# Two gated FFNs around an S5 and SSD mixer, with norms

A Trainium2 kernel in Tile, and a series of changes to it. Each change is traced through the code, then its result is given.

`dense` walks weight tiles over column blocks, by default three of 352 tokens, adds three float32r matmuls per K step into one PSUM bank per block, and hands the finished bank to an `evac` callback. Every K step ends in `tick`, which issues deferred steps from two background FIFO queues, queue 0 before queue 1, each step after its gap in ticks; `flush(q)` issues the rest of one queue. The mixer's main stream runs the projections `xbc` and `zed` per group, staging the rows of `xbc` in `raw` and `cacc` and sending results to the DRAM tiles `dC` and `dZ`, while queue 0 runs the S5 and then the SSD steps of the previous group and queue 1 runs the convolution taps. `mix_out` reloads the SSD output `dO` into the same two buffers, splits it into high and low parts and projects it into the residual `x`. Accesses to one tile are synchronised in the order in which the code issues them, so the issue order of the deferred steps decides what each read sees.

## The kernel

This version passes the check below. Parts that the changes do not touch are left out, as marked.

~~~python
from collections import deque
from contextlib import ExitStack
import numpy as np
import concourse.bass as bass
import concourse.tile as tile
from concourse import mybir
F32 = mybir.dt.float32
F32R = mybir.dt.float32r
I32 = mybir.dt.int32
AF = mybir.ActivationFunctionType
ALU = mybir.AluOpType
PSUM = bass.MemoryType.PSUM
DRAM = bass.MemoryType.DRAM
T = 1056
TP = 1024
BW = 352
BLOCKS = [(0, BW), (BW, BW), (2 * BW, BW)]
KD = 8
NH = 22
G4 = 4
NG5 = 32
NPAIR = 16
EPS = 1e-6
RND = 12582912.0
ADD, SUB, MUL = ALU.add, ALU.subtract, ALU.mult
class Slots:
    def __init__(self, pool, n, shape, dt, name):
        self.free = [pool.tile(shape, dt, name=f"{name}{i}") for i in range(n)]
    def get(self):
        return self.free.pop(0)
    def put(self, *t):
        self.free.extend(t)
class Build:
# ... lines 34 to 37 left out
    def tt(self, out, x, y, op, eng=None):
        (eng or self.nc.vector).tensor_tensor(out, x, y, op=op)
# ... lines 40 to 47 left out
    def act(self, out, x, f, **k):
        self.nc.scalar.activation(out, x, f, **k)
# ... lines 50 to 58 left out
    def tick(self):
        for q in range(2):
            self.since[q] += 1
            while self.bg[q] and self.since[q] >= self.bg[q][0][0]:
                _, fn = self.bg[q].popleft()
                self.since[q] = 0
                fn()
    def flush(self, q=0):
        while self.bg[q]:
            self.bg[q].popleft()[1]()
        self.since[q] = 0
# ... lines 70 to 99 left out
    def w_next(self):
        i = self.wi
        self.wi += 1
        self.w_pump()
        return i, self.wt[i]
    def w_done(self, i):
        self.wsp_free.put(*self.wt.pop(i))
    def dense(self, w, base, rhs, evac, kmajor=False, blocks=BLOCKS, M=128, step=None):
        nc = self.nc
        wh, wl = w
        K = len(rhs)
        step = M if step is None else step
        ps = {}
        def unit(k, b):
            c0, n = blocks[b]
            if k == 0:
                ps[b] = self.bank()
            p = ps[b][0:M, 0:n]
            kc = slice(base + k * step, base + k * step + M)
            xh, xl = rhs[k][0][:, c0:c0 + n], rhs[k][1][:, c0:c0 + n]
            nc.tensor.matmul(p, wh[:, kc], xh, start=(k == 0), stop=False)
            nc.tensor.matmul(p, wh[:, kc], xl, start=False, stop=False)
            nc.tensor.matmul(p, wl[:, kc], xh, start=False, stop=(k == K - 1))
            if k == K - 1:
                evac(b, c0, n, p)
            self.tick()
        if kmajor:
            for k in range(K):
                for b in range(len(blocks)):
                    unit(k, b)
        else:
            for b in range(len(blocks)):
                for k in range(K):
                    unit(k, b)
# ... lines 134 to 144 left out
    def rs_col(self, sums, n, y):
        nc = self.nc
        ps = self.abank()
        for c in range(9):
            m = min(128, T - c * 128)
            nc.tensor.matmul(ps[0:m, c:c + 1], sums[:, c * 128:c * 128 + m], self.ones[:, 0:1], start=True, stop=True)
        v, t = self.rv, self.rt
        nc.vector.memset(v, 1.0)
        self.ts(v[:, 0:8], ps[:, 0:8], 1.0 / n, MUL, EPS, ADD)
        self.ts(v[0:32, 8:9], ps[0:32, 8:9], 1.0 / n, MUL, EPS, ADD)
        self.act(t, v, AF.Sqrt)
        nc.vector.reciprocal(y, t)
        for _ in range(2):
            self.tt(t, y, y, MUL)
            self.tt(t, t, v, MUL)
            self.ts(t, t, -0.5, MUL, 1.5, ADD)
            self.tt(y, y, t, MUL)
    def rs_row(self, y, d):
        nc = self.nc
        ps = self.abank()
        nc.tensor.transpose(ps[0:9, 0:128], y, self.ident)
        nc.vector.tensor_copy(self.rr, ps[0:9, 0:128])
        nc.sync.dma_start(d, self.rr)
    def rs_load(self, d, dst):
        row = d.rearrange("a b -> (a b)")[0:T].rearrange("(o t) -> o t", o=1)
        self.nc.sync.dma_start(dst, row.broadcast_to([128, T]))
    def rs_steps(self, n, y, d, dst, gap0=14):
        self.later(gap0, lambda: self.rs_col(self.acc, n, y))
        self.later(3, lambda: self.rs_row(y, d))
        if dst is not None:
            self.later(0, lambda: self.rs_load(d, dst))
    def ffn(self, first, fin=None, last=None):
        nc = self.nc
        H = {}
        def gate_up(h):
            G = self.G
            i, w = self.w_next()
            def ev_gate(b, c0, n, p):
                c = slice(c0, c0 + n)
                g = self.tmp()
                self.tt(g[:, 0:n], p, self.rs[:, c], MUL)
                self.act(G[:, c], g[:, 0:n], AF.Silu)
                self.tt(G[:, c], G[:, c], self.rs[:, c], MUL, nc.gpsimd)
            self.dense(w, 0, self.xn, ev_gate, kmajor=(h == 0))
            self.w_done(i)
            i, w = self.w_next()
            hh, hl = self.H.get(), self.H.get()
            def ev_up(b, c0, n, p):
                c = slice(c0, c0 + n)
                g = self.tmp()
                self.tt(g[:, 0:n], p, G[:, c], MUL)
                self.act(hh[:, c], g[:, 0:n], AF.Copy)
                self.tt(hl[:, c], g[:, 0:n], hh[:, c].bitcast(F32), SUB)
            self.dense(w, 0, self.xn, ev_up)
            self.w_done(i)
            H[h] = (hh, hl)
        def down(hs):
            rhs = [H[h] for h in hs]
            for q in range(2):
                i, w = self.w_next()
                for mm in range(4):
                    m = q * 4 + mm
                    def ev(b, c0, n, p, m=m):
                        x = self.x[m][:, c0:c0 + n]
                        self.stt(x, p, 0.5, x, MUL, ADD)
                    self.dense(w, mm * 256, rhs, ev)
                    if fin and hs[-1] == NH - 1:
                        fin(m)
                self.w_done(i)
            for h in hs:
                self.H.put(*H.pop(h))
        for n in range(NH // 2):
            gate_up(2 * n)
            if n == 0 and first:
                first()
            if n:
                down([2 * n - 2, 2 * n - 1])
            gate_up(2 * n + 1)
        if last:
            last([H[NH - 2], H[NH - 1]])
        else:
            down([NH - 2, NH - 1])
    def tmp(self):
        t = self.tb.popleft()
        self.tb.append(t)
        return t
    def ffn_pool(self, st):
        P = st.enter_context(self.tc.tile_pool(name="ffn", bufs=1))
        self.H = Slots(P, 6, [128, T], F32R, "h")
        self.G = P.tile([128, T], F32, name="G")
        self.sq = P.tile([128, T], F32, name="sq")
        return P
    def build(self):
        tc, nc, a, o = self.tc, self.nc, self.a, self.o
        with ExitStack() as st:
            st.enter_context(tc.manual_schedule())
            P = st.enter_context(tc.tile_pool(name="all", bufs=1))
            self.D = st.enter_context(tc.tile_pool(name="dram", bufs=1, space=DRAM))
            pp = st.enter_context(tc.tile_pool(name="pp", bufs=1, space=PSUM))
            banks = [pp.tile([128, 512], F32, name=f"b{i}") for i in range(8)]
            self.ring, self.aring = deque(banks[0:6]), deque(banks[6:8])
            self.banks = banks
            xn = Slots(P, 16, [128, T], F32R, "xn")
            self.xn = [(xn.get(), xn.get()) for _ in range(KD)]
            self.x = [P.tile([128, T], F32, name=f"x{k}") for k in range(KD)]
            self.rs = P.tile([128, T], F32, name="rs")
            self.acc = P.tile([128, T], F32, name="acc")
            self.wraw_free = Slots(P, 2, [128, 1024], F32, "wr")
            self.wsp_free = Slots(P, 6, [128, 1024], F32R, "ws")
            self.tb = deque([P.tile([128, 384], F32, name=f"tb{i}") for i in range(4)])
            self.ident = P.tile([128, 128], F32, name="ident")
            self.ones = P.tile([128, 128], F32, name="ones")
            self.nrm = P.tile([128, 4, 8], F32, name="nrm")
            self.rv, self.rt = P.tile([128, 9], F32, name="rv"), P.tile([128, 9], F32, name="rt")
            self.ry, self.rr = P.tile([128, 9], F32, name="ry"), P.tile([9, 128], F32, name="rr")
            self.rsd = [self.D.tile([9, 128], F32, name=f"rsd{i}") for i in range(7)]
            self.r8, self.a4 = P.tile([128, NPAIR], F32, name="r8"), P.tile([128, 2, NPAIR], F32, name="a4")
            self.wseq, self.wd, self.wp, self.wi, self.wraw, self.wt = self.weights(), 0, 0, 0, {}, {}
            nc.scalar.dma_start(self.nrm, a["nrm"])
            for k in range(KD):
                nc.scalar.dma_start(self.x[k], a["x"][:, k, :])
            nc.vector.memset(self.ones, 1.0)
            nc.gpsimd.affine_select(self.ident, self.ones, pattern=[[-1, 128]], compare_op=ALU.is_equal, fill=0.0,
                                    base=0, channel_multiplier=1)
            with ExitStack() as ph:
                F = self.ffn_pool(ph)
                self.w_pump()
                for k in range(KD):
                    self.norm_tile(k, self.nrm[:, 0], self.sq)
                self.rs_steps(1024, self.ry, self.rsd[0], self.rs)
                self.ffn(lambda: self.s5_prep(F), lambda m: self.norm_tile(m, self.nrm[:, 1], self.sq))
                self.flush()
            self.mixer()
            with ExitStack() as ph:
                self.ffn_pool(ph)
                self.rs_steps(1024, self.ry, self.rsd[6], self.rs)
                self.ffn(None, None, self.final)
    def final(self, rhs):
        nc = self.nc
        ws = [self.w_next() for _ in range(2)]
        pend = []
        def finish(b):
            c0, n = BLOCKS[b]
            c = slice(c0, c0 + n)
            ps = self.abank()
            nc.tensor.matmul(ps[:, 0:n], self.ones, self.acc[:, c], start=True, stop=True)
            v, y, t = self.acc[:, c], self.rs[:, c], self.tmp()[:, 0:n]
            self.ts(v, ps[:, 0:n], 1.0 / 1024, MUL, EPS, ADD)
            self.act(y, v, AF.Abs_reciprocal_sqrt)
            for _ in range(2):
                self.tt(t, y, y, MUL)
                self.tt(t, t, v, MUL)
                self.ts(t, t, -0.5, MUL, 1.5, ADD)
                self.tt(y, y, t, MUL)
            for m in range(KD):
                x = self.x[m][:, c]
                self.tt(x, x, y, MUL, nc.gpsimd if m % 3 == 2 else nc.vector)
                nc.sync.dma_start(self.o["y"][:, m, c], x)
        for b in range(3):
            c0, n = BLOCKS[b]
            c = slice(c0, c0 + n)
            for m in range(KD):
                def ev(_, c0, n, p, m=m):
                    x = self.x[m][:, c]
                    self.stt(x, p, 0.5, x, MUL, ADD)
                    t = self.acc[:, c] if m == 0 else self.tmp()[:, 0:n]
                    self.act(t, x, AF.Square)
                    if m:
                        self.tt(self.acc[:, c], self.acc[:, c], t, ADD, nc.gpsimd)
                    self.act(x, x, AF.Copy, scale=self.nrm[:, 3, m:m + 1])
                self.dense(ws[m // 4][1], (m % 4) * 256, rhs, ev, blocks=[BLOCKS[b]])
            pend.append(b)
            if b:
                finish(pend.pop(0))
        finish(pend.pop(0))
        for i, _ in ws:
            self.w_done(i)
    def weights(self):
        a = self.a
        def ffn(f):
            gu, dn = a["gu" + f], a["dn" + f]
            s = []
            for n in range(NH // 2):
                s += [gu[2 * n, 0], gu[2 * n, 1]]
                if n:
                    s += [dn[n - 1, 0], dn[n - 1, 1]]
                s += [gu[2 * n + 1, 0], gu[2 * n + 1, 1]]
            return s + [dn[NH // 2 - 1, 0], dn[NH // 2 - 1, 1]]
# ... lines 333 to 339 left out
    def s5_prep(self, F):
        nc, a, D = self.nc, self.a, self.D
        L = self.later
        f = lambda name, *s, dt=F32: F.tile([128, *s], dt, name=name)
# ... lines 344 to 346 left out
        dsk = F.tile([16, NG5], F32, name="dsk")
# ... lines 348 to 354 left out
        kt = F.tile([16, 4, 240], F32, name="kt")
        kd = F.tile([16, 4, 16], F32, name="kd")
        e8 = f("e8", 2, NPAIR)
        tab = f("tab", 2, 2, 128)
        self.dV = D.tile([128, NPAIR, 2, 128], F32, name="dV")
        self.dW = D.tile([128, NPAIR, 2, 128], F32, name="dW")
        self.dT = D.tile([128, NG5, 128], F32, name="dT")
        self.dTab = D.tile([128, NPAIR, 2, 128], F32, name="dTab")
        tt, ts, stt = self.tt, self.ts, self.stt
        V = {}
# ... lines 365 to 383 left out
        self.i32 = f("i32", 16, dt=I32)
        def load():
            nc.sync.dma_start(par, a["s5p"])
            nc.sync.dma_start(dsk, a["s5d"])
            nc.gpsimd.memset(kt, 0.0)
# ... lines 389 to 471 left out
        def coef():
# ... lines 473 to 489 left out
            R, I = (t[:, :, None].broadcast_to(sh) for t in (fr, fi))
# ... lines 491 to 508 left out
        def kern(sl):
            ps = [self.abank(), self.abank()]
            for i in range(2):
                for e in range(2):
                    r = slice(64 * e, 64 * e + 64)
                    out = ps[e][0:16, 128 * i:128 * i + 128]
                    for n, (b, v) in enumerate(((bbr, vr), (bbi, vi))):
                        nc.tensor.matmul(out, b[r, 2 * sl + i], v[r, i, 0:8].rearrange("p n h -> p (n h)"),
                                         start=(n == 0), stop=(n == 1))
# ... lines 518 to 520 left out
            sh = [16, 4, 16]
            tt(kd, self.ident[0:16, None, 0:16].broadcast_to(sh), dsk[:, 4 * sl:4 * sl + 4, None].broadcast_to(sh), MUL)
            tt(kt[:, :, 112:128], kt[:, :, 112:128], kd, ADD)
            for s in range(8):
                nc.sync.dma_start(self.dT[16 * s:16 * s + 16, 4 * sl:4 * sl + 4], kt[:, :, 16 * s:16 * s + 128])
        def doubleus(sl):
            s2 = slice(2 * sl, 2 * sl + 2)
            sh = [128, 2, 8, 16]
            v = lambda t: t[:, s2, None, :].broadcast_to(sh)
            aR, aI = (t[:, s2, 0:8, None].broadcast_to(sh) for t in (pwr, pwi))
            q = lambda t: t[:, 0:256].rearrange("p (g n h) -> p g n h", g=2, n=8)
            self.cmul(wr, wi, v(bbr), v(bbi), aR, aI, q(t1), q(t2))
        def turn(sl):
            ps = self.abank()
            for i in range(2):
                for j, t in enumerate((wr, wi)):
                    nc.tensor.transpose(ps[:, (2 * i + j) * 128:(2 * i + j + 1) * 128],
                                        t[:, i].rearrange("p n h -> p (n h)"), self.ident)
            self.act(we.rearrange("p i j c -> p (i j c)"), ps, AF.Copy)
            nc.sync.dma_start(self.dW[:, 2 * sl:2 * sl + 2], we)
        def table(sl, part):
# ... lines 542 to 546 left out
            for n in ((1, 2, 4, 8, 16), (32, 64))[part]:
                sh = [128, 2, n]
                u1, u2 = (t[:, 0:2 * n].rearrange("p (g n) -> p g n", n=n) for t in (t1, t2))
                bR, bI = (t[:, :, n - 1:n].broadcast_to(sh) for t in (c, s))
                self.cmul(c[:, :, n:2 * n], s[:, :, n:2 * n], c[:, :, 0:n], s[:, :, 0:n], bR, bI, u1, u2)
            if part == 1:
                u1, u2 = (t[:, 0:256].rearrange("p (g n) -> p g n", g=2) for t in (t1, t2))
                self.unit(c, s, u1, u2)
                nc.sync.dma_start(self.dTab[:, s2], tab)
        L(6, load)
        for fn in (mag, angle, quadrant, powers, coef):
            L(16, fn)
# ... lines 559 to 561 left out
            for part in range(2):
                L(12, lambda sl=sl, part=part: table(sl, part))
    def unit(self, c, s, u1, u2):
        self.tt(u1, c, c, MUL)
        self.tt(u2, s, s, MUL)
        self.tt(u1, u1, u2, ADD)
        self.ts(u1, u1, -0.5, MUL, 1.5, ADD)
        self.tt(c, c, u1, MUL)
        self.tt(s, s, u1, MUL)
    def mixer(self):
        tc, nc, a, o, D = self.tc, self.nc, self.a, self.o, self.D
        L = self.later
        self.ring, self.aring = deque(self.banks[0:4]), deque(self.banks[4:8])
        self.dU = D.tile([128, NG5, 144], F32, name="dU")
        self.dY = D.tile([512, 8, 136], F32, name="dY")
        self.dC = D.tile([4, 5, 128, T], F32, name="dC")
        self.dZ = D.tile([4, 3, 128, T], F32, name="dZ")
        self.dO = D.tile([4, 3, 128, T], F32, name="dO")
        self.dA = D.tile([9, 24, 128], F32, name="dA")
        with ExitStack() as st:
            M = st.enter_context(tc.tile_pool(name="m1", bufs=1))
            f = lambda name, *s: M.tile([128, *s], F32, name=name)
            self.raw, self.cacc, self.csm = f("raw", 1152), f("cacc", 1083), f("csm", 32)
            cw, cb_ = f("cw", 20, 4), f("cb", 20)
            self.hist = deque(f(f"hist{i}", 8, 3) for i in range(2))
            self.cst = deque(f(f"cst{i}", 9, 3) for i in range(2))
            self.bglu, self.wn, self.dcol = f("bglu", 4), f("wn", 12), f("dcol", 12)
            self.dt, self.acum, self.dtd = f("dt", 9, 24), f("acum", 9, 24), f("dtd", 9, 24)
            self.cd, self.cds = f("cd", 8, 24), f("cds", 8, 24)
            self.cmask = f("cmask", 128)
            self.smask = M.tile([32, 32], F32, name="smask")
            self.bmask = M.tile([96, 8], F32, name="bmask")
            for t, n in ((cw, "cw"), (cb_, "cb"), (self.bglu, "bglu"), (self.wn, "wn"), (self.dcol, "dcol")):
                nc.sync.dma_start(t, a[n])
            nc.gpsimd.memset(self.raw, 0.0)
            def xbc(g, j):
                ti = 5 * g + j
                i, w = self.w_next()
                raw, ca = self.raw, self.cacc
                rb = raw[:, 1027:1083].rearrange("p (b q) -> p b q", q=7)
                hist, cst = self.hist[0], self.cst[0]
                self.hist.rotate(1)
                self.cst.rotate(1)
                nc.sync.dma_start(hist, a["hist"][:, ti])
                def ev(b, c0, n, p):
                    m = min(n, TP - c0)
                    self.tt(raw[:, 3 + c0:3 + c0 + m], p[:, 0:m], self.rs[:, c0:c0 + m], MUL)
                    if m < n:
                        v = lambda t: t.rearrange("p (b q) -> p b q", q=4)
                        self.tt(rb[:, :, 3:7], v(p[:, m:n]), v(self.rs[:, TP:T]), MUL)
                        nc.gpsimd.tensor_copy(rb[:, :, 0:3], hist)
                self.dense(w, 0, self.xn, ev)
                self.w_done(i)
                self.act(ca[:, 0:1080], raw[:, 0:1080], AF.Identity, scale=cw[:, ti, 0:1], bias=cb_[:, ti:ti + 1])
                def tap(k):
                    self.stt(ca[:, 0:1080], raw[:, k:1080 + k], cw[:, ti, k:k + 1], ca[:, 0:1080], MUL, ADD)
                def state():
                    nc.gpsimd.tensor_copy(cst[:, 0], raw[:, 1024:1027])
                    nc.gpsimd.tensor_copy(cst[:, 1:9], rb[:, :, 4:7])
                def out():
                    self.act(ca[:, 0:TP], ca[:, 0:TP], AF.Silu)
                    self.act(self.csm.rearrange("p (b l) -> p b l", l=4),
                             ca[:, 1027:1083].rearrange("p (b q) -> p b q", q=7)[:, :, 0:4], AF.Silu)
                    nc.scalar.dma_start(self.dC[g, j, :, 0:TP], ca[:, 0:TP])
                    nc.scalar.dma_start(self.dC[g, j, :, TP:T], self.csm)
                    nc.scalar.dma_start(o["conv"][:, ti], cst)
                L(1, lambda: (tap(1), state()), 1)
                L(2, lambda: tap(2), 1)
                L(2, lambda: tap(3), 1)
                L(2, out, 1)
            def zed(g, j):
                i, w = self.w_next()
                def ev(b, c0, n, p):
                    t = self.tmp()[:, 0:n]
                    self.tt(t, p, self.rs[:, c0:c0 + n], MUL)
                    self.act(t, t, AF.Silu)
                    nc.scalar.dma_start(self.dZ[g, j, :, c0:c0 + n], t)
                self.dense(w, 0, self.xn, ev)
                self.w_done(i)
            def group(g):
                for j in range(5):
                    xbc(g, j)
                if g == 3:
                    self.flush(1)
                    for j, t in enumerate((self.raw[:, 0:T], self.cacc[:, 0:T])):
                        nc.sync.dma_start(t, self.dO[0, j])
                for j in range(3):
                    zed(g, j)
            with ExitStack() as s5:
                S = s5.enter_context(tc.tile_pool(name="s5", bufs=1))
                us = self.raw.rearrange("p (s c) -> p s c", s=8)
                self.rs_steps(1024, self.ry, self.rsd[1], self.rs)
                for ft in range(4):
                    i, w = self.w_next()
                    def ev(b, c0, n, p):
                        m = min(n, TP - c0)
                        v = lambda t: t.rearrange("p (j s) -> p s j", s=8)
                        self.tt(us[:, :, 8 + c0 // 8:8 + (c0 + m) // 8], v(p[:, 0:m]), v(self.rs[:, c0:c0 + m]), MUL)
                        if m < n:
                            v = lambda t: t.rearrange("p (b l) -> p l b", l=4)
                            self.tt(us[:, 0:4, 0:8], v(p[:, m:n]), v(self.rs[:, TP:T]), MUL)
                            nc.gpsimd.tensor_copy(us[:, 4:8, 136:144], us[:, 0:4, 0:8])
                    self.dense(w, 0, self.xn, ev, kmajor=(ft == 0))
                    self.w_done(i)
                    for s in range(8):
                        d = self.dU[(7 - s) * 16:(8 - s) * 16, 8 * ft:8 * ft + 8].rearrange("h g c -> g h c")
                        nc.sync.dma_start(d, us[:, s])
                i, w = self.w_next()
                dtT = self.cacc
                def ev(b, c0, n, p):
                    nc.vector.tensor_copy(dtT[0:24, c0:c0 + n], p)
                self.dense(w, 0, self.xn, ev, M=24)
                self.w_done(i)
                nc.gpsimd.memset(self.raw[:, 0:3], 0.0)
                self.ssd_prep(S, dtT)
                self.s5_steps(S)
                group(0)
                self.flush()
            with ExitStack() as sd:
                S = sd.enter_context(tc.tile_pool(name="ssd", bufs=1))
                self.ssd_tiles(S)
                for g in range(1, 4):
                    self.ssd_steps(g - 1)
                    group(g)
                self.ssd_steps(3)
                for fn in self.tail:
                    L(8, fn)
                self.mix_out()
    def ssd_prep(self, S, dtT):
        nc, a, L = self.nc, self.a, self.later
        f = lambda name, *s: S.tile([128, *s], F32, name=name)
# ... lines 693 to 695 left out
        bsame = S.tile([32, 32], F32, name="bsame")
        trib = S.tile([32, 32], F32, name="trib")
        lam = S.tile([32, 8, 24], F32, name="lam")
        big = S.tile([24, T], F32, name="acT")
        fl = lambda t: t.rearrange("p c h -> p (c h)")
        dt, acum, dtd = self.dt, self.acum, self.dtd
        def first():
            nc.sync.dma_start(row, a["dtrow"].broadcast_to([128, 48]))
            ge, g = ALU.is_ge, nc.gpsimd
            g.affine_select(tri, self.ones, pattern=[[1, 128]], compare_op=ge, fill=0.0, base=0, channel_multiplier=-1)
            self.ts(self.cmask, tri, -1.0, ADD, 1e30, MUL)
# ... lines 707 to 714 left out
        def turn():
# ... lines 716 to 720 left out
            self.tt(x[:, 0:8], ps[:, 0:192].rearrange("p (c h) -> p c h", h=24),
                    self.ry[:, 0:8, None].broadcast_to([128, 8, 24]), MUL)
            self.ts(x[0:32, 8], ps[0:32, 192:216], self.ry[0:32, 8:9], MUL)
            self.tt(x, x, row[:, None, 0:24].broadcast_to([128, 9, 24]), ADD)
            self.stt(fl(t), fl(x), -1.0, fl(x), MUL, ALU.max)
            self.act(e, t, AF.Exp, scale=-1.0)
# ... lines 727 to 774 left out
    def s5_steps(self, S):
        nc, L, a, o = self.nc, self.later, self.a, self.o
        f = lambda name, *s: S.tile([128, *s], F32, name=name)
# ... lines 778 to 820 left out
        def rot(sl):
# ... lines 822 to 824 left out
            for X, x, y, op in ((Sr, zr, zi, SUB), (Si, zi, zr, ADD)):
# ... lines 826 to 829 left out
                self.tt(sp[:, j, s2], p1[:, :, 127], p2[:, :, 127], op)
                nc.gpsimd.tensor_copy(X[:, :, 0:8], s0[:, j, s2])
            if sl + 1 < 8:
                load_turn(sl + 1)
        def out(sl):
            q = sl % 2
            ps = [self.abank(), self.abank()]
            for i in range(2):
                for e in range(2):
                    p = ps[e][:, 136 * i:136 * i + 136]
                    r = slice(64 * e, 64 * e + 64)
                    nc.tensor.matmul(p, t5[:, 2 * i + e], u[q][:, 2 * i + e, 0:136], start=True, stop=False)
                    nc.tensor.matmul(p, v5[r, i, 0], Sr[r, i], start=False, stop=False)
                    nc.tensor.matmul(p, v5[r, i, 1], Si[r, i], start=False, stop=True)
            for e in range(2):
                self.act(ysb.rearrange("p (i e) c -> p i e c", e=2)[:, :, e], ps[e][:, 0:272].rearrange("p (i c) -> p i c", i=2),
                         AF.Copy)
            for i in range(4):
                h = 64 * sl + 16 * i
                nc.scalar.dma_start(self.dY[h:h + 16].rearrange("h t c -> t h c"), ysb[:, i])
            if sl + 1 < 8:
                load_out(sl + 1)
            if sl + 2 < 8:
                load_in(sl + 2)
        def start():
            nc.sync.dma_start(s0, a["s0"])
            nc.gpsimd.memset(coef, 0.0)
            nc.gpsimd.memset(Sr[:, :, 8:9], 0.0)
            nc.gpsimd.memset(Si[:, :, 8:9], 0.0)
            load_in(0)
            load_in(1)
            load_turn(0)
            load_out(0)
        def fin():
            nc.sync.dma_start(o["s5p"], sp)
            sh = [128, NPAIR, 8]
            t1, t2 = (t.rearrange("p g c -> p (g c)")[:, 0:128].rearrange("p (g b) -> p g b", b=8) for t in (p1, p2))
            ar, ai = (self.a4[:, j, :, None].broadcast_to(sh) for j in range(2))
            for j, (x, y, op) in enumerate(((s0[:, 0], s0[:, 1], SUB), (s0[:, 1], s0[:, 0], ADD))):
                self.tt(t1, x, ar, MUL)
                self.tt(t2, y, ai, MUL)
# ... lines 871 to 877 left out
            if sl:
                L(6, lambda sl=sl: out(sl - 1))
            if sl < 8:
                L(6, lambda sl=sl: rot(sl))
        L(2, fin)
    def ssd_tiles(self, S):
        f = lambda name, *s: S.tile([128, *s], F32, name=name)
        self.abc = f("abc", 6, 128)
        self.xb = deque(f(f"xb{i}", 5, 128) for i in range(3))
        self.zg = deque(f(f"zg{i}", 3, 128) for i in range(2))
        self.prod = deque((f(f"dec{i}", 6, 128), f(f"ce{i}", 6, 128), f(f"xd{i}", 384), f(f"xds{i}", 384), f(f"bt{i}", 128))
                          for i in range(2))
        self.hT, self.yf = f("hT", 384), f("yf", 3, 128)
        self.h0 = deque(f(f"h0{i}", 384) for i in range(3))
        self.ces, self.ys, self.xs, self.zs = f("ces", 6, 32), f("ys", 3, 32), f("xsm", 3, 32), f("zsm", 3, 32)
        self.bst = S.tile([96, 128], F32R, name="bst")
        self.bm = [S.tile([96, 128], F32R, name=f"bm{i}") for i in range(2)]
        self.xst = S.tile([96, 384], F32R, name="xst")
        self.tail = []
    def ssd_steps(self, g):
        nc, L, o = self.nc, self.later, self.o
        h6 = slice(6 * g, 6 * g + 6)
        cur = {}
        v6 = lambda t: t[:, 0:384].rearrange("p (r q) -> p r q", q=64)
        def load(c):
            n = 32 if c == 8 else 128
            cs = slice(128 * c, 128 * c + n)
            x = self.xb[0]
            self.xb.rotate(-1)
            nc.sync.dma_start(x[:, :, 0:n], self.dC[g, :, :, cs].rearrange("j p c -> p j c"))
            nc.sync.dma_start(self.abc[:, :, 0:n], self.dA[c:c + 1, h6, 0:n].broadcast_to([128, 6, n]))
            cur[c] = (x,)
        def load_z(c):
            n = 32 if c == 8 else 128
            z = self.zs if c == 8 else self.zg[0]
            if c < 8:
                self.zg.rotate(1)
            nc.sync.dma_start(z, self.dZ[g, :, :, 128 * c:128 * c + n].rearrange("j p c -> p j c"))
            cur["z", c] = z
        def stage_a(c):
            n = 32 if c == 8 else 128
            ab, xb = self.abc, cur[c][0]
            dec, ce, xd, xds, bt = prod = self.prod[0]
            self.prod.rotate(1)
            cur[c] += (prod,)
            Bm, Cm = xb[:, 0, 0:n], xb[:, 1, 0:n]
            mask = self.cmask if n == 128 else self.smask
            dec = dec[0:n, :, 0:n]
            for r in range(6):
                self.stt(dec[:, r], ab[0:n, r, 0:n], self.acum[0:n, c, 6 * g + r:6 * g + r + 1], mask, SUB, ALU.min)
            self.act(dec, dec, AF.Exp)
            ce = ce[:, :, 0:n] if n == 128 else self.ces
            self.act(ce, ab[:, :, 0:n], AF.Exp)
            p1, p2 = self.abank(), self.abank()
            nc.tensor.matmul(p2[0:n, 128:128 + n], Bm, Cm, start=True, stop=True)
            nc.tensor.transpose(p2[0:n, 0:128], Bm, self.ident)
            for j in range(3):
                nc.tensor.transpose(p1[0:n, 128 * j:128 * j + 128], xb[:, 2 + j, 0:n], self.ident)
            sh = [n, 6, 64]
            self.tt(v6(xd[0:n]), v6(p1[0:n]), self.dt[0:n, c, h6, None].broadcast_to(sh), MUL)
            self.tt(v6(xds[0:n]), v6(p1[0:n]), self.dtd[0:n, c, h6, None].broadcast_to(sh), MUL)
            self.tt(dec, dec, p2[0:n, None, 128:128 + n].broadcast_to([n, 6, n]), MUL)
            self.act(bt[0:n], p2[0:n, 0:128], AF.Copy)
            self.tt(ce, ce, xb[:, 1:2, 0:n].broadcast_to([128, 6, n]), MUL, nc.gpsimd)
            if c == 8:
                B, X = self.bst, self.xst
                b, x = bt[0:32], xds[0:32]
                self.act(B[0:32], b, AF.Copy)
                self.act(B[32:64], b, AF.Copy)
                self.tt(B[64:96], b, B[0:32].bitcast(F32), SUB)
                self.act(X[0:32], x, AF.Copy)
                self.act(X[64:96], x, AF.Copy)
                self.tt(X[32:64], x, X[0:32].bitcast(F32), SUB)
                nc.gpsimd.tensor_copy(self.xs, xb[:, 2:5, 0:n])
        def y_done(c, n, x, z, p3, s):
            cs = slice(128 * c, 128 * c + n)
            y = self.yf[:, :, 0:n]
            for j in range(3):
                self.stt(y[:, j], x[:, j], self.dcol[:, 3 * g + j:3 * g + j + 1], p3[:, j], MUL, ADD)
            self.tt(y, y, z, MUL)
            self.act(s, y, AF.Square)
            nc.scalar.dma_start(self.dO[g, :, :, cs].rearrange("j p c -> p j c"), y)
            self.tt(s[:, 0], s[:, 0], s[:, 1], ADD, nc.gpsimd)
            self.tt(self.acc[:, cs], s[:, 0], s[:, 2], ADD, nc.gpsimd)
        def stage_b(c):
            xb, (dec, ce, xd, xds, bt) = cur.pop(c)
            z = cur.pop(("z", c))
            p3, p4 = self.abank(), self.abank()
            for j in range(3):
                for off in range(2 if c else 1):
                    for e in range(2):
                        out = p3[64 * e:64 * e + 64, 128 * j:128 * j + 128]
                        r = 2 * j + e
                        lhs, rhs = ((xd, dec), (self.hT, ce))[off]
                        nc.tensor.matmul(out, lhs[:, 64 * r:64 * r + 64], rhs[:, r], start=(off == 0), stop=(off == 1 or c == 0))
            nc.tensor.matmul(p4[:, 0:384], bt, xds, start=True, stop=True)
            if c == 0:
                nc.vector.tensor_copy(self.hT, p4[:, 0:384])
            else:
                self.tt(v6(self.hT), v6(self.hT), self.cd[:, c, h6, None].broadcast_to([128, 6, 64]), MUL, nc.gpsimd)
                self.tt(self.hT, self.hT, p4[:, 0:384], ADD)
            y_done(c, 128, xb[:, 2:5], z, p3[:, 0:384].rearrange("p (j c) -> p j c", j=3), dec[:, 0:3])
            if c == 7:
                nc.sync.dma_start(o["ssdp"][g], self.hT)
        def sample_load(b):
            h0 = self.h0[0]
            self.h0.rotate(-1)
            nc.sync.dma_start(h0, self.a["h0"][g, :, b])
            cur["h", b] = h0
        def sample_b():
            _, (dec, ce, xd, xds, bt) = cur.pop(8)
            p3 = self.abank()
            for r in range(6):
                out = p3[64 * (r % 2):64 * (r % 2) + 64, 32 * (r // 2):32 * (r // 2) + 32]
                nc.tensor.matmul(out, xd[0:32, 64 * r:64 * r + 64], dec[0:32, r, 0:32], start=True, stop=True)
            nc.vector.tensor_copy(self.ys, p3[:, 0:96].rearrange("p (j c) -> p j c", j=3))
        def sample_m(b):
            self.ts(self.bm[b % 2], self.bst.bitcast(F32), self.bmask[:, b:b + 1], MUL)
        def sample_out(b):
            nc.scalar.dma_start(o["ssds"][g, :, b], cur.pop(("h", b)))
        def sample_h(b):
# ... lines 999 to 1001 left out
            if b + 2 < 8:
                sample_load(b + 2)
            for r in range(6):
                out = p[64 * (r % 2):64 * (r % 2) + 64, 384 + 4 * (r // 2):388 + 4 * (r // 2)]
                nc.tensor.matmul(out, h0[:, 64 * r:64 * r + 64], self.ces[:, r, 4 * b:4 * b + 4], start=True, stop=True)
            nc.tensor.matmul(p[:, 0:384], bm, self.xst, start=True, stop=True)
            self.tt(v6(h0), v6(h0), self.cds[:, b, h6, None].broadcast_to([128, 6, 64]), MUL, nc.gpsimd)
            y = self.ys[:, :, 4 * b:4 * b + 4]
            self.tt(y, y, p[:, 384:396].rearrange("p (j c) -> p j c", j=3), ADD)
            self.tt(h0, h0, p[:, 0:384], ADD)
            if b < 7:
                sample_m(b + 1)
        def sample_done():
            sample_out(7)
            y_done(8, 32, self.xs, self.zs, self.ys, self.xs)
        tail, self.tail = self.tail, [
            lambda: stage_b(7),
            lambda: self.rs_col(self.acc, 384, self.ry),
            lambda: self.rs_row(self.ry, self.rsd[2 + g]),
        ]
        L(1, lambda: (load(8), load_z(8)))
        for i in range(9):
            c = (i + 8) % 9
            L(6 if i else 12, lambda c=c: stage_a(c))
            if c != 7:
                L(0, lambda c=c: load((c + 1) % 9))
            if i == 0:
                for n, fn in enumerate(tail):
                    L(10 if n else 6, fn)
                L(0, lambda: (load_z(0), sample_load(0), sample_load(1), sample_m(0)))
            else:
                L(7, sample_b if i == 1 else lambda c=c: stage_b(c - 1))
                if c < 7:
                    L(0, lambda c=c: load_z(c + 1))
                L(6, lambda b=i - 1: sample_h(b))
        L(6, sample_done)
    def mix_out(self):
        nc = self.nc
        L = lambda gap, fn: self.later(gap, fn, 1)
        stage = [self.raw[:, 0:T], self.cacc[:, 0:T]]
        blocks = [(0, 384), (384, 384), (768, 288)]
        xn = self.xn
        R = {0: xn[0:3], "v": xn[3:7], "o5": [xn[7], *xn[0:3]], 1: xn[3:6], 2: xn[0:3], 3: xn[5:8]}
        def fetch(g, j, t):
            nc.sync.dma_start(t, self.dO[g, j])
        def split(g, j, t):
            hi, lo = R[g][j]
            w = self.wn[:, 3 * g + j:3 * g + j + 1]
            if g:
                self.tt(t, t, self.rs, MUL, nc.gpsimd)
            self.act(hi, t, AF.Copy, scale=w)
            self.stt(lo, t, w, hi.bitcast(F32), MUL, SUB)
        def load_steps(g, gap):
            L(gap, lambda: (self.rs_load(self.rsd[2 + g], self.rs), fetch(g, 0, stage[0]), fetch(g, 1, stage[1])))
            L(gap, lambda: (split(g, 0, stage[0]), fetch(g, 2, stage[0])))
            L(gap, lambda: split(g, 1, stage[1]))
            L(gap, lambda: split(g, 2, stage[0]))
        def vfetch(k, t):
            y = self.dY[128 * k:128 * k + 128]
            nc.sync.dma_start(t[:, 0:TP].rearrange("p (s c) -> p s c", s=8), y[:, :, 8:136])
            nc.sync.dma_start(t[:, TP:T].rearrange("p (s c) -> p s c", s=4), y[:, 0:4, 0:8])
# ... lines 1063 to 1067 left out
        def glu():
            V, O5 = R["v"], R["o5"]
            for q in range(2):
                i, w = self.w_next()
                for mm in range(2):
                    m = 2 * q + mm
                    def ev(b, c0, n, p, m=m):
                        s, v = self.tmp(), self.tmp()
                        self.act(s[:, 0:n], p, AF.Sigmoid, bias=self.bglu[:, m:m + 1])
                        vh, vl = V[m]
                        self.tt(v[:, 0:n], vh[:, c0:c0 + n].bitcast(F32), vl[:, c0:c0 + n].bitcast(F32), ADD)
                        self.tt(s[:, 0:n], s[:, 0:n], v[:, 0:n], MUL)
                        e = min(n, TP - c0)
                        parts = [(s[:, 0:e].rearrange("p (s j) -> p s j", j=128),
                                  lambda t: t[:, 0:TP].rearrange("p (j s) -> p s j", s=8)[:, c0 // 128:(c0 + e) // 128])]
                        if e < n:
                            parts.append((s[:, e:n].rearrange("p (l b) -> p l b", b=8),
                                          lambda t: t[:, TP:T].rearrange("p (b l) -> p l b", l=4)))
                        hi, lo = O5[m]
                        for x, view in parts:
                            self.act(view(hi), x, AF.Copy)
                            self.tt(view(lo), x, view(hi).bitcast(F32), SUB)
                    self.dense(w, mm * 512, V, ev, blocks=blocks)
                self.w_done(i)
        def project(rhs, done=None, kmajor=False, scaled=False):
            K = len(rhs)
            for q in range(4):
                i, w = self.w_next()
                for mm in range(2):
                    m = 2 * q + mm
                    def ev(b, c0, n, p, m=m):
                        x = self.x[m][:, c0:c0 + n]
                        if scaled:
                            t = self.tmp()[:, 0:n]
                            self.tt(t, p, self.rs[:, c0:c0 + n], MUL)
                            self.tt(x, x, t, ADD, nc.gpsimd)
                        else:
                            self.tt(x, x, p, ADD)
                    self.dense(w, mm * K * 128, rhs, ev, kmajor=kmajor and m == 0)
                    if done:
                        done(m)
                self.w_done(i)
        split(0, 0, stage[0])
        self.rs_load(self.rsd[2], self.rs)
        fetch(0, 2, stage[0])
        split(0, 1, stage[1])
        split(0, 2, stage[0])
        for k in range(4):
            L(3 if k < 2 else 8, lambda k=k: vfetch(k, stage[k % 2]))
            if k:
                L(6, lambda k=k: vsplit(k - 1, stage[(k - 1) % 2]))
        L(8, lambda: vsplit(3, stage[1]))
        project(R[0], kmajor=True, scaled=True)
        self.flush(1)
        glu()
        load_steps(1, 12)
        project(R["o5"], kmajor=True)
        self.flush(1)
        load_steps(2, 12)
        project(R[1])
        self.flush(1)
        self.flush(0)
        load_steps(3, 12)
        project(R[2])
        self.flush(1)
        def done(m):
            if m < 5:
                self.norm_tile(m, self.nrm[:, 2], self.raw[:, 0:T])
        project(R[3], done)
        for m in range(5, 8):
            self.norm_tile(m, self.nrm[:, 2], self.raw[:, 0:T])
def _tiles(w, k):
    K, N = w.shape
    return w.reshape(k, 128, N // 128, 128).transpose(2, 1, 0, 3).reshape(N // 128, 128, K)
def _group(w, k, m):
    return w.reshape(k, 128, 8 // m, m, 128).transpose(2, 1, 3, 0, 4).reshape(8 // m, 128, m * k * 128)
def _cols(v):
    return v.reshape(-1, 128).T
# ... lines 1146 to 1189 left out
_OUTS = {"y": [128, 8, T], "s5p": [128, 2, 16], "s5s": [128, 2, 16, 8], "ssdp": [4, 128, 384], "ssds": [4, 128, 8, 384],
# ... lines 1191 to 1203 left out
def _trace(nc, arrays):
    ins = {k[3:]: nc.dram_tensor(k, v.shape, mybir.dt.from_np(v.dtype), kind="ExternalInput").ap() for k, v in arrays.items()}
    outs = {k: nc.dram_tensor("out_" + k, s, F32, kind="ExternalOutput").ap() for k, s in _OUTS.items()}
# ... lines 1207 to 1217 left out
~~~

## The check

Each version is built for the chip and then run in the instruction-level simulator with its race detector on. The run must end, and the outputs must be finite and agree with the reference within bounds. A version can fail by a data race (a PSUM bank conflict among them), a semaphore race, a deadlock, NaN or inf, wrong values, a read of memory that it has not written, or a refusal by the build. The simulator fills memory that was never written with NaN and refuses most reads of bytes that still belong to an earlier tile. Tile gives a tile its slot at its first write; tiles of one tag take their slots in the order in which the code first writes them, while other ready work may be reordered; a deadlock over slots is found when the kernel is built.

## Change 1, to the kernel above

~~~diff
--- before.py
+++ after.py
@@ -641,10 +641,6 @@
             def group(g):
                 for j in range(5):
                     xbc(g, j)
-                if g == 3:
-                    self.flush(1)
-                    for j, t in enumerate((self.raw[:, 0:T], self.cacc[:, 0:T])):
-                        nc.sync.dma_start(t, self.dO[0, j])
                 for j in range(3):
                     zed(g, j)
             with ExitStack() as s5:
~~~

The change removes from `group` the step that, at `g == 3`, calls `self.flush(1)` and copies `dO[0, 0]` and `dO[0, 1]` into `raw` and `cacc` ahead of the `zed` calls. Two things are to be checked: whether `stage[0]` and `stage[1]` hold `dO[0, 0]` and `dO[0, 1]` when `split` reads them, and whether the last `xbc` steps on queue 1 finish with `raw` and `cacc` before `mix_out` reuses them.

`stage` in `mix_out` is `[self.raw[:, 0:T], self.cacc[:, 0:T]]`. The function opens with `split(0, 0, stage[0])`, `fetch(0, 2, stage[0])`, `split(0, 1, stage[1])` and `split(0, 2, stage[0])`, so it fetches only `j = 2` for group 0. Rows 0 and 1 came from the removed loop. The last writer of both buffers is now `xbc(3, 4)`: `raw` holds its unfiltered projection and `cacc` its convolved rows, after `Silu` in columns 0 to 1023. Neither holds any part of `dO[0]`.

`xbc(3, 4)` queues four steps on queue 1 with gaps 1, 2, 2 and 2, which need 7 ticks. The three `zed` calls give 3 x 24 = 72 ticks and work in `tmp()` tiles only. Every step has therefore issued before `mix_out` touches the buffers, and this place holds without `flush(1)`.

The first place decides. `split` scales the wrong rows by `wn` into `R[0][0]` and `R[0][1]`, and `project(R[0], kmajor=True, scaled=True)` adds a product with two of three K slices wrong to every `self.x[m]`, prefill and sample columns alike. `y` is finite and wrong throughout.

Verdict: it gives wrong values.

Result: the version gave wrong values.

~~~text
output 0 (1, 1024, 1024): relative error 5.389e-01 (under 2e-2 is asked for); farthest at (0, 126, 281): 2.6086905002593994 for -0.6190318465232849
output 1 (8, 4, 1024): relative error 5.455e-01 (under 2e-2 is asked for); farthest at (1, 2, 201): -1.8072725534439087 for 1.3152540922164917
output 2 (1, 1, 32, 64): relative error 6.081e-06 (under 2e-2 is asked for); farthest at (0, 0, 15, 46): -0.047577109187841415 for -0.04758114740252495
output 3 (1, 1, 32, 64): relative error 5.957e-06 (under 2e-2 is asked for); farthest at (0, 0, 15, 46): -0.05240977928042412 for -0.05240589380264282
output 4 (1, 1, 24, 64, 128): relative error 5.944e-06 (under 2e-2 is asked for); farthest at (0, 0, 7, 21, 61): 1.7301579713821411 for 1.7301713228225708
[cut]
~~~

## Change 2, to the kernel above

~~~diff
--- before.py
+++ after.py
@@ -251,7 +251,7 @@
             self.acc = P.tile([128, T], F32, name="acc")
             self.wraw_free = Slots(P, 2, [128, 1024], F32, "wr")
             self.wsp_free = Slots(P, 6, [128, 1024], F32R, "ws")
-            self.tb = deque([P.tile([128, 384], F32, name=f"tb{i}") for i in range(4)])
+            self.tb = deque([P.tile([128, 384], F32, name=f"tb{i}") for i in range(3)])
             self.ident = P.tile([128, 128], F32, name="ident")
             self.ones = P.tile([128, 128], F32, name="ones")
             self.nrm = P.tile([128, 4, 8], F32, name="nrm")
@@ -571,7 +571,7 @@
     def mixer(self):
         tc, nc, a, o, D = self.tc, self.nc, self.a, self.o, self.D
         L = self.later
-        self.ring, self.aring = deque(self.banks[0:4]), deque(self.banks[4:8])
+        self.ring, self.aring = deque(self.banks[0:3]), deque(self.banks[3:8])
         self.dU = D.tile([128, NG5, 144], F32, name="dU")
         self.dY = D.tile([512, 8, 136], F32, name="dY")
         self.dC = D.tile([4, 5, 128, T], F32, name="dC")
@@ -610,6 +610,7 @@
                         v = lambda t: t.rearrange("p (b q) -> p b q", q=4)
                         self.tt(rb[:, :, 3:7], v(p[:, m:n]), v(self.rs[:, TP:T]), MUL)
                         nc.gpsimd.tensor_copy(rb[:, :, 0:3], hist)
+                        nc.gpsimd.memset(raw[:, 0:3], 0.0)
                 self.dense(w, 0, self.xn, ev)
                 self.w_done(i)
                 self.act(ca[:, 0:1080], raw[:, 0:1080], AF.Identity, scale=cw[:, ti, 0:1], bias=cb_[:, ti:ti + 1])
@@ -631,20 +632,18 @@
                 L(2, out, 1)
             def zed(g, j):
                 i, w = self.w_next()
+                t = (self.raw, self.cacc)[j % 2][:, 0:T]
                 def ev(b, c0, n, p):
-                    t = self.tmp()[:, 0:n]
-                    self.tt(t, p, self.rs[:, c0:c0 + n], MUL)
+                    self.tt(t[:, c0:c0 + n], p, self.rs[:, c0:c0 + n], MUL)
+                def out():
                     self.act(t, t, AF.Silu)
-                    nc.scalar.dma_start(self.dZ[g, j, :, c0:c0 + n], t)
+                    nc.scalar.dma_start(self.dZ[g, j], t)
                 self.dense(w, 0, self.xn, ev)
                 self.w_done(i)
+                L(2, out, 1)
             def group(g):
                 for j in range(5):
                     xbc(g, j)
-                if g == 3:
-                    self.flush(1)
-                    for j, t in enumerate((self.raw[:, 0:T], self.cacc[:, 0:T])):
-                        nc.sync.dma_start(t, self.dO[0, j])
                 for j in range(3):
                     zed(g, j)
             with ExitStack() as s5:
@@ -672,7 +671,6 @@
                     nc.vector.tensor_copy(dtT[0:24, c0:c0 + n], p)
                 self.dense(w, 0, self.xn, ev, M=24)
                 self.w_done(i)
-                nc.gpsimd.memset(self.raw[:, 0:3], 0.0)
                 self.ssd_prep(S, dtT)
                 self.s5_steps(S)
                 group(0)
@@ -887,7 +885,7 @@
         self.zg = deque(f(f"zg{i}", 3, 128) for i in range(2))
         self.prod = deque((f(f"dec{i}", 6, 128), f(f"ce{i}", 6, 128), f(f"xd{i}", 384), f(f"xds{i}", 384), f(f"bt{i}", 128))
                           for i in range(2))
-        self.hT, self.yf = f("hT", 384), f("yf", 3, 128)
+        self.hT, self.hS, self.yf = f("hT", 384), f("hS", 384), f("yf", 3, 128)
         self.h0 = deque(f(f"h0{i}", 384) for i in range(3))
         self.ces, self.ys, self.xs, self.zs = f("ces", 6, 32), f("ys", 3, 32), f("xsm", 3, 32), f("zsm", 3, 32)
         self.bst = S.tile([96, 128], F32R, name="bst")
@@ -974,8 +972,9 @@
             if c == 0:
                 nc.vector.tensor_copy(self.hT, p4[:, 0:384])
             else:
-                self.tt(v6(self.hT), v6(self.hT), self.cd[:, c, h6, None].broadcast_to([128, 6, 64]), MUL, nc.gpsimd)
-                self.tt(self.hT, self.hT, p4[:, 0:384], ADD)
+                self.tt(self.hT, self.hS, p4[:, 0:384], ADD)
+            if c < 7:
+                self.tt(v6(self.hS), v6(self.hT), self.cd[:, c + 1, h6, None].broadcast_to([128, 6, 64]), MUL, nc.gpsimd)
             y_done(c, 128, xb[:, 2:5], z, p3[:, 0:384].rearrange("p (j c) -> p j c", j=3), dec[:, 0:3])
             if c == 7:
                 nc.sync.dma_start(o["ssdp"][g], self.hT)
@@ -1107,11 +1106,14 @@
                     if done:
                         done(m)
                 self.w_done(i)
-        split(0, 0, stage[0])
+        self.flush(1)
         self.rs_load(self.rsd[2], self.rs)
-        fetch(0, 2, stage[0])
-        split(0, 1, stage[1])
-        split(0, 2, stage[0])
+        fetch(0, 0, stage[1])
+        fetch(0, 1, stage[0])
+        split(0, 0, stage[1])
+        fetch(0, 2, stage[1])
+        split(0, 1, stage[0])
+        split(0, 2, stage[1])
         for k in range(4):
             L(3 if k < 2 else 8, lambda k=k: vfetch(k, stage[k % 2]))
             if k:
~~~

The change stages `zed` through `raw` and `cacc` with a deferred `out`, moves the `raw[:, 0:3]` clear and `dO[0]` fetches, adds `hS`, and resizes `tb` and the bank rings. Two things are to be checked: whether `hS` holds `hT` scaled by `cd[:, c]` when `stage_b(c)` adds `p4`, and whether every `dZ[g, j]` write is issued before `load_z(8)` reads it.

`stage_b(0)` copies `p4` into `hT` and writes `hS` as `hT` times `self.cd[:, c + 1, h6, None]`, index 1. Each later `stage_b(c)` runs its matmuls on the old `hT`, sets `hT` to `hS` plus `p4`, and for `c < 7` writes `hS` with index `c + 1`. The chunks run in order on queue 0, so `hS` carries index `c` when `stage_b(c)` adds. This place holds.

`zed` queues `L(2, out, 1)` after its own last tick. `zed(0, 2)` ends `group(0)`, and the `self.flush()` behind it drains queue 0 alone and sets `since[0]` to 0. `ssd_steps(0)` then puts `L(1, lambda: (load(8), load_z(8)))` at the head of the empty queue 0.

The next tick falls in the `dense` of `xbc(1, 0)`. `tick` serves queue 0 first: 1 >= 1, and `load_z(8)` issues. Only afterwards can queue 1 issue `out`. The planes `dZ[0, 0]` and `dZ[0, 1]` are written, but the 128 x 32 part of `dZ[0, 2]` is read with no earlier write to wait for. It is never-written memory, which the simulator fills with NaN.

Verdict: it produces NaN or inf.

Result: the version produced NaN or inf.

~~~text
NonfiniteError: dZ_6790 has 4096 nan elements, 33.33333333333333%
~~~

## Change 3, to the kernel above

~~~diff
--- before.py
+++ after.py
@@ -251,7 +251,7 @@
             self.acc = P.tile([128, T], F32, name="acc")
             self.wraw_free = Slots(P, 2, [128, 1024], F32, "wr")
             self.wsp_free = Slots(P, 6, [128, 1024], F32R, "ws")
-            self.tb = deque([P.tile([128, 384], F32, name=f"tb{i}") for i in range(4)])
+            self.tb = deque([P.tile([128, 384], F32, name=f"tb{i}") for i in range(3)])
             self.ident = P.tile([128, 128], F32, name="ident")
             self.ones = P.tile([128, 128], F32, name="ones")
             self.nrm = P.tile([128, 4, 8], F32, name="nrm")
@@ -277,6 +277,7 @@
             self.mixer()
             with ExitStack() as ph:
                 self.ffn_pool(ph)
+                self.ring, self.aring = deque(self.banks[0:6]), deque(self.banks[6:8])
                 self.rs_steps(1024, self.ry, self.rsd[6], self.rs)
                 self.ffn(None, None, self.final)
     def final(self, rhs):
@@ -571,7 +572,7 @@
     def mixer(self):
         tc, nc, a, o, D = self.tc, self.nc, self.a, self.o, self.D
         L = self.later
-        self.ring, self.aring = deque(self.banks[0:4]), deque(self.banks[4:8])
+        self.ring, self.aring = deque(self.banks[0:3]), deque(self.banks[3:8])
         self.dU = D.tile([128, NG5, 144], F32, name="dU")
         self.dY = D.tile([512, 8, 136], F32, name="dY")
         self.dC = D.tile([4, 5, 128, T], F32, name="dC")
@@ -610,6 +611,7 @@
                         v = lambda t: t.rearrange("p (b q) -> p b q", q=4)
                         self.tt(rb[:, :, 3:7], v(p[:, m:n]), v(self.rs[:, TP:T]), MUL)
                         nc.gpsimd.tensor_copy(rb[:, :, 0:3], hist)
+                        nc.gpsimd.memset(raw[:, 0:3], 0.0)
                 self.dense(w, 0, self.xn, ev)
                 self.w_done(i)
                 self.act(ca[:, 0:1080], raw[:, 0:1080], AF.Identity, scale=cw[:, ti, 0:1], bias=cb_[:, ti:ti + 1])
@@ -641,10 +643,6 @@
             def group(g):
                 for j in range(5):
                     xbc(g, j)
-                if g == 3:
-                    self.flush(1)
-                    for j, t in enumerate((self.raw[:, 0:T], self.cacc[:, 0:T])):
-                        nc.sync.dma_start(t, self.dO[0, j])
                 for j in range(3):
                     zed(g, j)
             with ExitStack() as s5:
@@ -672,7 +670,6 @@
                     nc.vector.tensor_copy(dtT[0:24, c0:c0 + n], p)
                 self.dense(w, 0, self.xn, ev, M=24)
                 self.w_done(i)
-                nc.gpsimd.memset(self.raw[:, 0:3], 0.0)
                 self.ssd_prep(S, dtT)
                 self.s5_steps(S)
                 group(0)
@@ -887,7 +884,7 @@
         self.zg = deque(f(f"zg{i}", 3, 128) for i in range(2))
         self.prod = deque((f(f"dec{i}", 6, 128), f(f"ce{i}", 6, 128), f(f"xd{i}", 384), f(f"xds{i}", 384), f(f"bt{i}", 128))
                           for i in range(2))
-        self.hT, self.yf = f("hT", 384), f("yf", 3, 128)
+        self.hT, self.hS, self.yf = f("hT", 384), f("hS", 384), f("yf", 3, 128)
         self.h0 = deque(f(f"h0{i}", 384) for i in range(3))
         self.ces, self.ys, self.xs, self.zs = f("ces", 6, 32), f("ys", 3, 32), f("xsm", 3, 32), f("zsm", 3, 32)
         self.bst = S.tile([96, 128], F32R, name="bst")
@@ -974,8 +971,9 @@
             if c == 0:
                 nc.vector.tensor_copy(self.hT, p4[:, 0:384])
             else:
-                self.tt(v6(self.hT), v6(self.hT), self.cd[:, c, h6, None].broadcast_to([128, 6, 64]), MUL, nc.gpsimd)
-                self.tt(self.hT, self.hT, p4[:, 0:384], ADD)
+                self.tt(self.hT, self.hS, p4[:, 0:384], ADD)
+            if c < 7:
+                self.tt(v6(self.hS), v6(self.hT), self.cd[:, c + 1, h6, None].broadcast_to([128, 6, 64]), MUL, nc.gpsimd)
             y_done(c, 128, xb[:, 2:5], z, p3[:, 0:384].rearrange("p (j c) -> p j c", j=3), dec[:, 0:3])
             if c == 7:
                 nc.sync.dma_start(o["ssdp"][g], self.hT)
@@ -1019,7 +1017,7 @@
             lambda: self.rs_col(self.acc, 384, self.ry),
             lambda: self.rs_row(self.ry, self.rsd[2 + g]),
         ]
-        L(1, lambda: (load(8), load_z(8)))
+        L(1, lambda: load(8))
         for i in range(9):
             c = (i + 8) % 9
             L(6 if i else 12, lambda c=c: stage_a(c))
@@ -1028,7 +1026,7 @@
             if i == 0:
                 for n, fn in enumerate(tail):
                     L(10 if n else 6, fn)
-                L(0, lambda: (load_z(0), sample_load(0), sample_load(1), sample_m(0)))
+                L(0, lambda: (load_z(8), load_z(0), sample_load(0), sample_load(1), sample_m(0)))
             else:
                 L(7, sample_b if i == 1 else lambda c=c: stage_b(c - 1))
                 if c < 7:
@@ -1107,11 +1105,14 @@
                     if done:
                         done(m)
                 self.w_done(i)
-        split(0, 0, stage[0])
+        self.flush(1)
         self.rs_load(self.rsd[2], self.rs)
-        fetch(0, 2, stage[0])
-        split(0, 1, stage[1])
-        split(0, 2, stage[0])
+        fetch(0, 0, stage[1])
+        fetch(0, 1, stage[0])
+        split(0, 0, stage[1])
+        fetch(0, 2, stage[1])
+        split(0, 1, stage[0])
+        split(0, 2, stage[1])
         for k in range(4):
             L(3 if k < 2 else 8, lambda k=k: vfetch(k, stage[k % 2]))
             if k:
~~~

The change resizes `tb` and the mixer's bank rings, moves the `raw[:, 0:3]` clear into `xbc`, adds `hS`, delays `load_z(8)`, and moves the first `dO[0]` fetches into `mix_out`. Two things are to be checked: whether `zs` holds the current group's `dZ` columns when `sample_done` reads it, and whether each `split(0, j, ...)` reads a stage buffer holding `dO[0, j]`.

`zs` is written only by `load_z(8)` and read by `y_done` in `sample_done`. Both are queue 0 steps of one `ssd_steps(g)`, the read last, and the next group's load is queued behind it. `zed` issues its `dZ[g, j, :, c0:c0 + n]` stores inside `ev`, so all 9 stores of a group precede the call of `ssd_steps(g)`. `load_z(8)` does not rotate `zg`. `zs` holds the current group's columns.

`mix_out` first flushes queue 1, then loads `dO[0, 0]` into `stage[1]` and `dO[0, 1]` into `stage[0]`. `split(0, 0, stage[1])` is issued before `fetch(0, 2, stage[1])` reuses that buffer, and the other two splits name the buffers last fetched. `dO[0]` is complete: `ssd_steps(0)` needs 171 ticks of the 192 in `group(1)`, and its `stage_b(7)` issues 19 ticks into `group(2)`.

The clear of `raw[:, 0:3]` runs in the third block's `ev` (320 < 352), ahead of the filter. `hS` is formed with index `c + 1` and used by the next chunk, and three mixer banks serve three blocks.

Verdict: it passes the check.

Result: the version passed the check.

## Change 4, on top of change 3

~~~diff
--- before.py
+++ after.py
@@ -277,7 +277,6 @@
             self.mixer()
             with ExitStack() as ph:
                 self.ffn_pool(ph)
-                self.ring, self.aring = deque(self.banks[0:6]), deque(self.banks[6:8])
                 self.rs_steps(1024, self.ry, self.rsd[6], self.rs)
                 self.ffn(None, None, self.final)
     def final(self, rhs):
@@ -633,13 +632,15 @@
                 L(2, out, 1)
             def zed(g, j):
                 i, w = self.w_next()
+                t = (self.raw, self.cacc)[j % 2][:, 0:T]
                 def ev(b, c0, n, p):
-                    t = self.tmp()[:, 0:n]
-                    self.tt(t, p, self.rs[:, c0:c0 + n], MUL)
+                    self.tt(t[:, c0:c0 + n], p, self.rs[:, c0:c0 + n], MUL)
+                def out():
                     self.act(t, t, AF.Silu)
-                    nc.scalar.dma_start(self.dZ[g, j, :, c0:c0 + n], t)
+                    nc.scalar.dma_start(self.dZ[g, j], t)
                 self.dense(w, 0, self.xn, ev)
                 self.w_done(i)
+                L(2, out, 1)
             def group(g):
                 for j in range(5):
                     xbc(g, j)
@@ -971,9 +972,8 @@
             if c == 0:
                 nc.vector.tensor_copy(self.hT, p4[:, 0:384])
             else:
-                self.tt(self.hT, self.hS, p4[:, 0:384], ADD)
-            if c < 7:
-                self.tt(v6(self.hS), v6(self.hT), self.cd[:, c + 1, h6, None].broadcast_to([128, 6, 64]), MUL, nc.gpsimd)
+                self.tt(v6(self.hT), v6(self.hT), self.cd[:, c, h6, None].broadcast_to([128, 6, 64]), MUL, nc.gpsimd)
+                self.tt(self.hT, self.hT, p4[:, 0:384], ADD)
             y_done(c, 128, xb[:, 2:5], z, p3[:, 0:384].rearrange("p (j c) -> p j c", j=3), dec[:, 0:3])
             if c == 7:
                 nc.sync.dma_start(o["ssdp"][g], self.hT)
~~~

The change stages `zed` through `raw` and `cacc` with a deferred `out`, scales `hT` in place again, and leaves the mixer's bank rings in force for the second `ffn`. Two things are to be checked: whether the last `xbc` taps have read `raw` before `zed` writes it, and whether `dZ[g, 2]` is written before `load_z(8)` reads it.

`xbc(g, 4)` leaves four steps on queue 1 with gaps 1, 2, 2 and 2, issued at ticks 1, 3, 5 and 7 of the following `dense`. Its taps and `state` read `raw` at ticks 1 to 5. `zed(g, 0)` first writes `raw` in the `ev` of its first block, in the unit with `k == 7`, after 7 ticks. Each tap's read is issued earlier, so the write waits for it. `cacc` is first overwritten in `zed(g, 1)`, after `out` at tick 7.

The `out` of `zed(g, 2)` has gap 2 and heads queue 1, so it issues within two ticks of `group(g + 1)`. `load_z(8)` stands behind gaps 1 and 12 on queue 0, tick 13 or later. For `g = 3` the `self.flush(1)` opening `mix_out` issues `out` before any further tick. The store always precedes the load.

`xbc` rewrites columns 3 to 1082 of `raw` and clears 0 to 2, so no staged gate reaches the filter. `hT` is scaled only after the matmuls that read it. The second `ffn` opens three blocks at once, which the three ring banks cover.

Verdict: it passes the check.

Result: the version passed the check.

## Change 5, on top of change 4

~~~diff
--- before.py
+++ after.py
@@ -610,7 +610,6 @@
                         v = lambda t: t.rearrange("p (b q) -> p b q", q=4)
                         self.tt(rb[:, :, 3:7], v(p[:, m:n]), v(self.rs[:, TP:T]), MUL)
                         nc.gpsimd.tensor_copy(rb[:, :, 0:3], hist)
-                        nc.gpsimd.memset(raw[:, 0:3], 0.0)
                 self.dense(w, 0, self.xn, ev)
                 self.w_done(i)
                 self.act(ca[:, 0:1080], raw[:, 0:1080], AF.Identity, scale=cw[:, ti, 0:1], bias=cb_[:, ti:ti + 1])
@@ -972,8 +971,9 @@
             if c == 0:
                 nc.vector.tensor_copy(self.hT, p4[:, 0:384])
             else:
-                self.tt(v6(self.hT), v6(self.hT), self.cd[:, c, h6, None].broadcast_to([128, 6, 64]), MUL, nc.gpsimd)
-                self.tt(self.hT, self.hT, p4[:, 0:384], ADD)
+                self.tt(self.hT, self.hS, p4[:, 0:384], ADD)
+            if c < 7:
+                self.tt(v6(self.hS), v6(self.hT), self.cd[:, c + 1, h6, None].broadcast_to([128, 6, 64]), MUL, nc.gpsimd)
             y_done(c, 128, xb[:, 2:5], z, p3[:, 0:384].rearrange("p (j c) -> p j c", j=3), dec[:, 0:3])
             if c == 7:
                 nc.sync.dma_start(o["ssdp"][g], self.hT)
~~~

The change removes the `memset` of `raw[:, 0:3]` from `ev` in `xbc` and has `stage_b` keep the decayed state in `hS` for the next chunk. Two things are to be checked: whether `hS` holds `hT` scaled by `cd[:, c]` when `stage_b(c)` adds `p4`, and whether `raw[:, 0:3]` is zero whenever `xbc` filters `raw`.

`stage_b(0)` sets `hT` from `p4` and writes `hS` as `hT` times index 1 of `cd`. For `c` from 1 to 7 the matmuls read the old `hT`, `hT` becomes `hS` plus `p4`, and for `c < 7` `hS` is rewritten with index `c + 1`. Chunks run in order on queue 0, so `hS` carries index `c` at each add, and this place holds.

`ev` in `xbc` writes `raw` from column 3 to 1026 and `rb` from 1027 to 1082. Columns 0 to 2 had the removed `memset` as their only clear after the S5 phase. There `us[:, 0:4, 0:8]` takes sample projections, and `us[:, 0]` is `raw[:, 0:144]`, so `group(0)` filters those values. Before groups 1 to 3, `zed(g - 1, 2)` stages its gate in `raw[:, 0:T]`.

The filter forms column `t` from `raw` columns `t` to `t + 3`. Prefill tokens 0, 1 and 2 thus take in three, two and one finite foreign values, in B, C and x of all four groups. Samples use `hist` in `rb[:, :, 0:3]` and stay right. `y` is wrong from its first token.

Verdict: it gives wrong values.

Result: the version gave wrong values.

~~~text
output 0 (1, 1024, 1024): relative error 2.258e-02 (under 2e-2 is asked for); farthest at (0, 0, 144): 1.2315753698349 for -0.5723490715026855
output 1 (8, 4, 1024): relative error 1.145e-06 (under 2e-2 is asked for); farthest at (6, 1, 916): -0.5824460983276367 for -0.5824528336524963
output 2 (1, 1, 32, 64): relative error 6.081e-06 (under 2e-2 is asked for); farthest at (0, 0, 15, 46): -0.047577109187841415 for -0.04758114740252495
output 3 (1, 1, 32, 64): relative error 5.957e-06 (under 2e-2 is asked for); farthest at (0, 0, 15, 46): -0.05240977928042412 for -0.05240589380264282
output 4 (1, 1, 24, 64, 128): relative error 2.022e-05 (under 2e-2 is asked for); farthest at (0, 0, 9, 35, 42): 0.061658162623643875 for 0.06157941371202469
[cut]
~~~

## Change 6, on top of change 4

~~~diff
--- before.py
+++ after.py
@@ -644,6 +644,10 @@
             def group(g):
                 for j in range(5):
                     xbc(g, j)
+                if g == 3:
+                    self.flush(1)
+                    for j, t in enumerate((self.raw[:, 0:T], self.cacc[:, 0:T])):
+                        nc.sync.dma_start(t, self.dO[0, j])
                 for j in range(3):
                     zed(g, j)
             with ExitStack() as s5:
@@ -671,6 +675,7 @@
                     nc.vector.tensor_copy(dtT[0:24, c0:c0 + n], p)
                 self.dense(w, 0, self.xn, ev, M=24)
                 self.w_done(i)
+                nc.gpsimd.memset(self.raw[:, 0:3], 0.0)
                 self.ssd_prep(S, dtT)
                 self.s5_steps(S)
                 group(0)
@@ -972,8 +977,9 @@
             if c == 0:
                 nc.vector.tensor_copy(self.hT, p4[:, 0:384])
             else:
-                self.tt(v6(self.hT), v6(self.hT), self.cd[:, c, h6, None].broadcast_to([128, 6, 64]), MUL, nc.gpsimd)
-                self.tt(self.hT, self.hT, p4[:, 0:384], ADD)
+                self.tt(self.hT, self.hS, p4[:, 0:384], ADD)
+            if c < 7:
+                self.tt(v6(self.hS), v6(self.hT), self.cd[:, c + 1, h6, None].broadcast_to([128, 6, 64]), MUL, nc.gpsimd)
             y_done(c, 128, xb[:, 2:5], z, p3[:, 0:384].rearrange("p (j c) -> p j c", j=3), dec[:, 0:3])
             if c == 7:
                 nc.sync.dma_start(o["ssdp"][g], self.hT)
~~~

The change adds a `flush(1)` and copies of `dO[0]` into `raw` and `cacc` before the last `zed` calls, adds a `raw[:, 0:3]` clear before `ssd_prep`, and carries decayed state in `hS`. Two things are to be checked: whether `mix_out` fetches each `dO[0, j]` after the last `zed` use of its stage buffer, and whether `hS` holds `hT` scaled by `cd[:, c]` when `stage_b(c)` reads it.

At `g == 3` the added `self.flush(1)` issues the last `xbc` steps before the copies overwrite `raw` and `cacc`. `dO[0]` is fully written by then: `ssd_steps(0)` takes 171 of the 192 ticks in `group(1)`, and `stage_b(7)` issues 19 ticks into `group(2)`. The `zed` calls then overwrite both copies, `raw` for `j` 0 and 2, `cacc` for `j` 1, so nothing reads them.

The `out` of `zed(3, 1)` issues inside the `dense` of `zed(3, 2)`, and `self.flush(1)` in `mix_out` issues the last one on `raw`. Only then come `fetch(0, 0, stage[1])` and `fetch(0, 1, stage[0])`, and `fetch(0, 2, stage[1])` follows `split(0, 0, stage[1])`. Every split reads a fresh fetch. The extra clear of `raw[:, 0:3]` is ordered behind the S5 stores of `us`, and `xbc` still clears those columns itself.

`stage_b(0)` writes `hS` with index 1 of `cd`. Each later `stage_b(c)` adds `hS` to `p4` after its matmuls have read `hT`, and for `c < 7` rewrites `hS` with index `c + 1`. The index is `c` at every add.

Verdict: it passes the check.

Result: the version passed the check.

## Change 7, to the kernel above

~~~diff
--- before.py
+++ after.py
@@ -631,13 +631,15 @@
                 L(2, out, 1)
             def zed(g, j):
                 i, w = self.w_next()
+                t = (self.raw, self.cacc)[j % 2][:, 0:T]
                 def ev(b, c0, n, p):
-                    t = self.tmp()[:, 0:n]
-                    self.tt(t, p, self.rs[:, c0:c0 + n], MUL)
+                    self.tt(t[:, c0:c0 + n], p, self.rs[:, c0:c0 + n], MUL)
+                def out():
                     self.act(t, t, AF.Silu)
-                    nc.scalar.dma_start(self.dZ[g, j, :, c0:c0 + n], t)
+                    nc.scalar.dma_start(self.dZ[g, j], t)
                 self.dense(w, 0, self.xn, ev)
                 self.w_done(i)
+                L(2, out, 1)
             def group(g):
                 for j in range(5):
                     xbc(g, j)
~~~

The change has `zed` gather its product in `raw` or `cacc` and queues a step that applies `Silu` to the whole row and stores it to `dZ[g, j]`. Two things are to be checked: whether `raw[:, 0:3]` is zero when the next group's `xbc` filters `raw`, and whether `raw` and `cacc` hold `dO[0, 0]` and `dO[0, 1]` when `split` reads them in `mix_out`.

After the S5 projections `raw[:, 0:3]` is cleared once, by `nc.gpsimd.memset(self.raw[:, 0:3], 0.0)` before `group(0)`. `zed(g, 0)` and `zed(g, 2)` now write `raw[:, 0:T]`, so groups 1 to 3 would filter gate values there. At `g == 3` the copies of `dO[0]` precede the `zed` calls, which overwrite both buffers before `split` reads them. Both places break, yet each yields finite wrong values, and a third place is reached earlier.

`zed` now stores to `dZ` only in `out`, queued with `L(2, out, 1)` after the last tick of its `dense`. `zed(0, 2)` ends `group(0)`; `self.flush()` drains queue 0 only. `ssd_steps(0)` then heads queue 0 with `L(1, lambda: (load(8), load_z(8)))`.

At the first tick of `xbc(1, 0)`, before that call filters anything, `tick` takes queue 0 first: `since[0]` is 1, and `load_z(8)` issues ahead of the pending `out`. It reads columns 1024 to 1055 of all three planes, and `dZ[0, 2]` was never written. That third of the read is NaN in the simulator.

Verdict: it produces NaN or inf.

Result: the version produced NaN or inf.

~~~text
NonfiniteError: dZ_6791 has 4096 nan elements, 33.33333333333333%
~~~
